# A change to a kernel

A Trainium2 kernel in Tile. Each change is traced through the code before it is run; then its result is given, and at the end why.

## The inputs

From the reference program:

~~~python
D_MODEL = 1024
BATCH = 1
SEQ = 512
DEPTH = 2
DEC_BATCH = 8
DEC_SEQ = 8
PAST_LEN = 4096
PAGE_SIZE = 128
N_META = 16
N_MIXERS = 2
N_LAYERS_A = (DEPTH + 1) // 2
N_LAYERS_B = DEPTH // 2
S5_WIDTH = D_MODEL
S5_GROUP = 16
S5_GROUPS = S5_WIDTH // S5_GROUP
S5_STATE = 64
RG_WIDTH = D_MODEL
RG_BLOCKS = 4
RG_BLOCK = RG_WIDTH // RG_BLOCKS
RG_CONV = 4
RG_C = 8.0
FF_WIDTH = 2816
FF_CONV = 3
DN_ALPHA = (2 * DEPTH) ** 0.25
DN_BETA = (8 * DEPTH) ** -0.25
LN_EPS = 1e-5
kernel_name = "s5_rglru_convffn_deepnorm_meta_step"
~~~

The reference program's inputs, by name, type and shape:

~~~text
x_prompt: float32 [1, 512, 1024]
x_sample: float32 [8, 8, 1024]
state_s5_re: float32 [1, 8, 64, 64]
state_s5_im: float32 [1, 8, 64, 64]
state_rg_h: float32 [1, 8, 1024]
state_rg_conv: float32 [1, 8, 3, 1024]
state_ffn_conv: float32 [2, 8, 2, 5632]
meta_tokens: float32 [16, 1024]
s5_w_in: float32 [1, 1024, 1024]
s5_lam_re: float32 [1, 64, 64]
s5_lam_im: float32 [1, 64, 64]
s5_log_step: float32 [1, 64]
s5_b_re: float32 [1, 64, 64, 16]
s5_b_im: float32 [1, 64, 64, 16]
s5_c_re: float32 [1, 64, 16, 64]
s5_c_im: float32 [1, 64, 16, 64]
s5_d: float32 [1, 1024]
s5_w_out: float32 [1, 1024, 2048]
rg_w_in: float32 [1, 1024, 2048]
rg_conv_w: float32 [1, 4, 1024]
rg_conv_b: float32 [1, 1024]
rg_w_gates: float32 [1, 4, 256, 512]
rg_b_gates: float32 [1, 2048]
rg_lam: float32 [1, 1024]
rg_w_out: float32 [1, 1024, 1024]
ffn_w_up: float32 [2, 1024, 5632]
ffn_conv_w: float32 [2, 3, 5632]
ffn_conv_b: float32 [2, 5632]
ffn_w_down: float32 [2, 2816, 1024]
ln_g: float32 [2, 2, 1024]
ln_b: float32 [2, 2, 1024]
~~~

## The kernel

This version passes the check below. Parts that the changes do not touch are left out, as marked.

~~~python
import math
from contextlib import ExitStack
import concourse.bass as bass
import concourse.tile as tile
from concourse import mybir
from concourse.masks import make_identity
F32 = mybir.dt.float32
F32R = mybir.dt.float32r
I32 = mybir.dt.int32
AF = mybir.ActivationFunctionType
ALU = mybir.AluOpType
P = 128
NT = 592
TP = 528
HALF = 296
C0 = 216
DM = 8
FT = 22
NP = 32
CH = 8
# ... lines 21 to 23 left out
EPS = 1e-5
MAGIC = 1.5 * 2.0 ** 23
GROUPS = ((0, 8), (8, 15), (15, 22))
AHEAD = (8, 15)
NQ = 4
# ... lines 29 to 36 stand in the diff
SM_COLS = dict(fcw=(0, 264), fcb=(264, 352), rcw=(352, 384), rcb=(384, 392), bg=(392, 408), lam=(408, 416),
               lng=(416, 448), lnb=(448, 480), h0=(480, 544), rhist=(544, 736))
SM_N = 736
def ffn_keys(l):
    keys = []
    up = lambda q: [("up", l, q), ("up", l, q + FT)]
    done = 0
    for g, (k0, k1) in enumerate(GROUPS):
# ... lines 45 to 56 left out
def trunk(tc, x, xn, s5p, s5bc, smp, fhist, w5i, w5o, wri, wrg, wro, wup, wdn, o_y, o_s5, o_rgh, o_rgc, o_ffc):
    nc = tc.nc
    V, G, A, T = nc.vector, nc.gpsimd, nc.scalar, nc.tensor
    with ExitStack() as ctx:
        cst = ctx.enter_context(tc.tile_pool(name="cst", bufs=1))
        wp = ctx.enter_context(tc.tile_pool(name="wp", bufs=1))
# ... lines 63 to 75 stand in the diff
                return w5i[key[1]], 8
            if kind == "s5out":
                return w5o[key[1]], 8
            if kind == "rgin":
                return wri[key[1]], 8
# ... lines 81 to 93 left out
        at = {"load": 0, "hi": 0, "conv": 0, "get": 0}
        def load(to):
            while at["load"] < min(to, len(keys)):
                src, kk = source(keys[at["load"]])
                t = wp.tile([P, 8, P], F32, tag="wraw", name="wraw", bufs=3)
                nc.sync.dma_start(t[:, 0:kk, :], src)
                raw[at["load"]] = (t, kk)
                at["load"] += 1
        def convert_hi(to):
            while at["hi"] < min(to, len(keys)):
                t, kk = raw[at["hi"]]
                hi = wp.tile([P, 8, P], F32R, tag="whi", name="whi", bufs=4)
                A.activation(hi[:, 0:kk, :], t[:, 0:kk, :], AF.Copy)
                ready[at["hi"]] = [hi, None]
                at["hi"] += 1
        def convert_lo(to, eng=V):
            while at["conv"] < min(to, len(keys)):
                t, kk = raw.pop(at["conv"])
                hi = ready[at["conv"]][0]
                lo = wp.tile([P, 8, P], F32R, tag="wlo", name="wlo", bufs=4)
                eng.tensor_tensor(lo[:, 0:kk, :], t[:, 0:kk, :], hi[:, 0:kk, :].bitcast(F32), op=ALU.subtract)
                ready[at["conv"]][1] = lo
                at["conv"] += 1
# ... lines 117 to 121 left out
        def weights(key, ahead=True, eng=V):
            i = at["get"]
            assert keys[i] == key, (keys[i], key)
            at["get"] += 1
            if ahead:
                pump(i + 5, i + 3, eng)
            return ready.pop(i)
        def mm3(out, w, k, xh, xl, start, stop):
            hi, lo = w
# ... lines 131 to 133 left out
        def part(ps, w, srcs, cols, k0=0, k1=None, first=True, last=True, wk=0):
            k1 = len(srcs) if k1 is None else k1
            into(ps[:, C0 + cols[0]:C0 + cols[1]], w, srcs, cols, k0, k1, first, last, wk)
        def into(out, w, srcs, cols, k0, k1, first, last, wk=0):
            c0, c1 = cols
# ... lines 139 to 141 left out
        def split(src, hi, lo, scols=slice(0, NT)):
# ... lines 143 to 148 left out
        sm = cst.tile([P, SM_N], F32, name="sm")
        smc = lambda n: sm[:, SM_COLS[n][0]:SM_COLS[n][1]]
# ... lines 151 to 153 left out
        rcb, bg, lam = smc("rcb"), smc("bg"), smc("lam")
        lng = smc("lng").rearrange("p (i m) -> p i m", m=DM)
        lnb = smc("lnb").rearrange("p (i m) -> p i m", m=DM)
        h0 = smc("h0").rearrange("p (m s) -> p m s", s=8)
# ... lines 158 to 186 stand in the diff
        def glu_part(m, h, k1, ahead=True):
            if m not in GW:
                GW[m] = (weights(("s5out", m), ahead), weights(("s5out", m + DM), ahead))
            ps, k0 = GL.pop((m, h), None) or (psum(), 0)
            c0, c1 = FULL[h]
            for i, w in enumerate(GW[m]):
                for k in range(k0, k1):
                    mm3(ps[:, 512 * i:512 * i + HALF], w, k, GY[k][0][:, c0:c1], GY[k][1][:, c0:c1], k == 0, k == DM - 1)
            GL[m, h] = ps, k1
# ... lines 196 to 202 stand in the diff
            bB = s5.tile([P, DM, 2, NQ * 16], F32, name="bB")
            col = lambda n: sp0[:, S5_COLS[n][0]:S5_COLS[n][1]]
            lre, lim, ls, dsk = col("lre"), col("lim"), col("ls"), col("dsk")
            sb = s5.tile([P, 2 * CH - 1, 16], F32, name="lagsb")
            G.memset(sb[:, 0:CH - 1, :], 0.0)
            diag = s5.tile([P, 16], F32, name="diag")
            G.tensor_copy(diag, ident[:, 0:16])
# ... lines 210 to 214 left out
            sel_a, sel_b = (s5.tile([P, NQ, 16, CH], F32, name=f"sel{n}") for n in range(2))
            for n in range(4):
                rows = slice(32 * n, 32 * n + 32)
                G.tensor_copy(sel_a[rows], ident[rows, rows].rearrange("p (i j) -> p i j", i=NQ)[:, :, None, :].to_broadcast(
                    [32, NQ, 16, CH]))
            for n in range(2):
                rows = slice(64 * n, 64 * n + 64)
                G.tensor_copy(sel_b[rows], ident[rows, rows].rearrange("p (i h) -> p i h", i=NQ)[:, :, :, None].to_broadcast(
                    [64, NQ, 16, CH]))
            apr, api, nai = (s5.tile([P, NP, CH + 1], F32, name=f"ap{n}") for n in range(3))
            G.memset(apr[:, :, 0:1], 1.0)
            G.memset(api[:, :, 0:1], 0.0)
# ... lines 227 to 246 stand in the diff
                cnt[0] += 1
                if shape is not None:
                    return s5.tile(shape, dt, name=f"sp{cnt[0]}")
# ... lines 250 to 338 stand in the diff
                t = wide()
                t1, t2 = (t[:, i, 0:64 * n].rearrange("p (q i h) -> p q i h", q=n, h=16) for i in range(2))
                qv = [v[:, NQ * a0:NQ * a1].rearrange("p (q i) -> p q i", i=NQ)[:, :, :, None].to_broadcast(shape)
                      for v in (qr, qi)]
                br, bi = (bB[:, a0:a1, a].rearrange("p q (i h) -> p q i h", h=16) for a in range(2))
                for (a, b, op), r in zip(((br, bi, ALU.subtract), (bi, br, ALU.add)), range(2)):
                    V.tensor_tensor(t1, a, qv[0], op=ALU.mult)
                    V.tensor_tensor(t2, b, qv[1], op=ALU.mult)
                    V.tensor_tensor(bb[:, a0:a1, r], t1, t2, op=op)
            sm8 = s5.tile([P, 2, NP, 8], F32, name="sm8")
            m8b = m8[:, :, None].to_broadcast([P, NP, 8])
            hold = s5.tile([P, NP, 2, 9], F32, name="hold")
            sxt = [s5.tile([P, 2, NQ, NK + 1], F32, name=f"sx{b}") for b in range(2)]
            for t in sxt:
                G.memset(t[:, :, :, 0:1], 0.0)
            U, XW, CC, BST, VV, BT, TOE = {}, {}, {}, {}, {}, {}, {}
# ... lines 355 to 377 stand in the diff
            def phases(a):
                n2 = 2 * NQ
                ph = s5.tile([P, NK, n2], I32, tag="ph", name="ph")
                V.tensor_copy(ph[:, 0, :], ph8[:, n2 * a:n2 * a + n2])
                n = 1
                while n < KP:
                    w = min(n, KP - n)
                    V.tensor_tensor(ph[:, n:n + w, :], ph[:, 0:w, :], ph[:, n - 1:n, :].to_broadcast([P, w, n2]),
                                    op=ALU.add)
                    n += w
                V.tensor_copy(ph[:, KP:NK, :], ph[:, 0:1, :].to_broadcast([P, NK - KP, n2]))
                pc = s5.tile([P, NK, n2], I32, tag="t", name="pc", bufs=4)
                V.tensor_tensor(pc.rearrange("p k q -> p (k q)"), ph.rearrange("p k q -> p (k q)"),
                                quarter.to_broadcast([P, NK * n2]), op=ALU.add)
                PH[a] = ph, pc
            def tables(a):
                for t, c in zip(PH.pop(a), (HALF, 0)):
                    for i in range(2):
                        A.activation(RES[2 * a + i][:, c:c + HALF].rearrange("p (q k) -> p q k", q=NQ),
                                     t[:, :, NQ * i:NQ * i + NQ].rearrange("p k i -> p i k"), AF.Sin,
                                     scale=2 * math.pi / 2.0 ** 32)
            def fetch_c(q):
                CC[q] = s5.tile([P, 256], F32, tag="bc", name="bc", bufs=2)
                nc.sync.dma_start(CC[q], s5bc[q, :, 128:384])
            def assemble(q):
                cc = CC[q].rearrange("p (a i g h) -> p a i g h", a=2, g=2, h=16)
                c = s5.tile([P, 2, NQ, 16], F32, tag="cq", name="cq", bufs=2)
                bst = bsts[q % 2]
                for g in range(2):
                    rows = slice(64 * g, 64 * g + 64)
                    A.activation(c[rows, 0], cc[rows, g, :, g, :], AF.Copy)
                    A.activation(c[rows, 1], cc[rows, 1 - g, :, g, :], AF.Copy, scale=-1.0)
                    for r in range(2):
# ... lines 411 to 417 stand in the diff
                A.activation(dst, pt[:, 0:n * P].rearrange("p (n s) -> p n s", n=n), AF.Copy)
            def turn_b(a0, a1):
# ... lines 420 to 445 stand in the diff
                sh = [P, NQ, CH, 16]
                for m, (a, b) in enumerate(((0, apr), (1, api), (0, nai), (1, apr))):
                    G.tensor_tensor(v[:, m], c[:, a, :, None, :].to_broadcast(sh),
# ... lines 449 to 455 stand in the diff
                for n in range(4):
                    for i in range(NQ):
                        T.matmul(pl[32 * i:32 * i + 32, 16:P], bst[:, n // 2, i, :],
                                 v[:, n, i, 0:CH - 1, :].rearrange("p d h -> p (d h)"), start=n == 0, stop=n == 3)
                BST[q] = pl
            def windows(q):
                pl = BST.pop(q)
                A.activation(sb[:, CH:2 * CH - 1, :].rearrange("p d h -> p (d h)"), pl[:, 16:P], AF.Copy)
# ... lines 464 to 466 left out
                src = bass.AP(tensor=sb.tensor, offset=sb.offset, ap=[sb.ap[0], [16, CH], [1, P]])
                nc.sync.dma_start(TOE[q].rearrange("g (h j) c -> (g h) j c", j=CH), src)
            def fetch_lags(q):
                lagged = s5.tile([P, NG, P], F32, tag="lagged", name="lagged", bufs=2)
                nc.sync.dma_start(lagged, TOE[q].rearrange("g p c -> p g c"))
                TOE[q] = lagged
            def decays(q):
                d0 = s5.tile([P, NQ, NK], F32, tag="d0", name="d0")
                A.activation(d0, m8[:, NQ * q:NQ * q + NQ, None].to_broadcast([P, NQ, NK]), AF.Copy)
                G.memset(d0[:, :, 0:1], 0.0)
                G.memset(d0[:, :, KP:NK], 0.0)
# ... lines 478 to 493 stand in the diff
                cs_ = RES[q].rearrange("p (a t) -> p a t", a=2)
                a, b = (v[:, None, :].to_broadcast(both) for v in ST.pop(q))
                m1, m2 = wide(), wide()
                V.tensor_tensor(m1, a, cs_, op=ALU.mult)
                V.tensor_tensor(m2, b, cs_, op=ALU.mult)
                V.tensor_tensor(m1[:, 0], m1[:, 0], m2[:, 1], op=ALU.add)
                V.tensor_tensor(m1[:, 1], m2[:, 0], m1[:, 1], op=ALU.subtract)
                v = m1.rearrange("p a (q k) -> p a q k", q=NQ)[:, :, :, KP:NK]
# ... lines 502 to 506 left out
            def turned(q):
# ... lines 508 to 513 left out
                quad = lambda t: t.rearrange("p (q k) -> p q k", q=NQ)
                V.tensor_tensor(sx[:, 0, :, 1:NK + 1], quad(m2[:, 0]), quad(m3[:, 1]), op=ALU.subtract)
                V.tensor_tensor(sx[:, 1, :, 1:NK + 1], quad(m2[:, 1]), quad(m3[:, 0]), op=ALU.add)
            def ends(q):
                sx, n = sxt[q % 2], slice(NQ * q, NQ * q + NQ)
                A.activation(hold[:, n].rearrange("p n r s -> p r n s"), sx[:, :, :, KP:NK + 1], AF.Copy)
                A.activation(sx[:, :, :, KP:NK], sp1[:, :, n, :], AF.Copy)
# ... lines 521 to 547 stand in the diff
            def residual(m0, m1):
                for m in range(m0, m1):
                    nc.sync.dma_start(RES[m], xn[m])
            def split_gy(q, eng=V):
                GY[q] = hlpair()
                gy = RES[q].rearrange("p (j k) -> p k j", j=CH)
# ... lines 554 to 666 stand in the diff
            return [(wk.tile([P, NT], F32R, tag="hb", name="hi", bufs=16),
                     wk.tile([P, NT], F32R, tag="hb", name="lo", bufs=16)) for _ in range(DM)]
        def stat(tag):
            return wk.tile([P, NT], F32, tag=tag, name=tag)
        class Norm:
            def __init__(self, i, scale=1.0):
                self.i, self.eps = i, scale * EPS
# ... lines 674 to 765 left out
        def skewed(ms, prod, evac, norm, cols, hl, nxt, n, cuts, plan, slots=None, out=None, tail=4):
# ... lines 767 to 837 left out
        def whole(slots, m, cols):
            ps = psum()
# ... lines 840 to 848 left out
        def glu_prod(m, h, k0, k1, ahead=True):
            if (m, h) == (1, 0):
                pump(16, 14)
            glu_part(m, h, k1, ahead)
        def glu_evac(m, h):
            ps = GL.pop((m, h))[0]
            cs_ = slice(HALF * h, HALF * h + HALF)
            t = tmp()
            A.activation(t[:, cs_], ps[:, 512:512 + HALF], AF.Tanh, scale=0.5)
# ... lines 858 to 865 stand in the diff
                        {"late": lambda: (A.activation(scr, scr, AF.Tanh), convert_hi(at["conv"] + 2)),
                         0: [lambda: convert_lo(at["hi"], G)], 1: [0], 3: [1],
                         5: [lambda: convert(at["conv"] + 1, G)]}, tail=2)
        def ffn(l, *args):
            with tc.tile_pool(name=f"ff{l}", bufs=1) as fp:
                return ffn_in(fp, l, *args)
        def ffn_in(fp, l, HL, u0, d0, i_norm, hl_out, opened, nxt, out):
# ... lines 873 to 878 left out
            th = fp.tile([P, 2 * FT, 8], F32, name="th")
# ... lines 880 to 886 left out
            def conv(m):
                ps, _ = ups.pop(m)
# ... lines 889 to 975 left out
        V.tensor_tensor(uu, al, lam, op=ALU.min)
        _, uu = expm1(wk, uu, [P, DM], "sp")
        A.activation(l1, uu, AF.Ln, bias=1.0)
        V.tensor_scalar(e1, l1, -1.0, None, op0=ALU.mult)
        ey, _ = expm1(wk, e1, [P, DM], "spn")
        sp2, sp4 = sc("sp2", DM), sc("sp4", DM)
        V.scalar_tensor_tensor(uu, ey, 1.0, uu, op0=ALU.add, op1=ALU.mult)
        V.tensor_tensor(uu, uu, ey, op=ALU.add)
        V.tensor_tensor(l1, l1, uu, op=ALU.add)
        V.tensor_scalar(al, al, 0.0, None, op0=ALU.max)
        V.tensor_tensor(l1, l1, al, op=ALU.add)
        V.tensor_scalar(sp2, l1, 2.0, None, op0=ALU.mult)
        V.tensor_scalar(sp4, l1, -4.0, None, op0=ALU.mult)
        bgh = sc("bgh", 2 * DM)
        V.tensor_scalar(bgh, bg, 0.5, None, op0=ALU.mult)
# ... lines 991 to 994 left out
        G.tensor_tensor(hc, rh, wb(0, 3), op=ALU.mult)
# ... lines 996 to 1002 left out
        rg = rgs.enter_context(tc.tile_pool(name="rg", bufs=1))
        YH, XC, GT = [], {}, {}
# ... lines 1005 to 1092 left out
        held, slots = {}, {}
        def ro_prod(m, h, k0, k1, ahead=True):
# ... lines 1095 to 1144 left out
    s5p = np.concatenate([
        state(a["s5_lam_re"][0]), state(a["s5_lam_im"][0]),
        state(np.repeat(a["s5_log_step"][0][:, None], 64, 1)), dsk,
        state(s0[0]), state(s0[1]), stacked(*s0).reshape(P, -1)], 1)
# ... lines 1149 to 1153 left out
    s5bc = np.concatenate([b, c], 2)
# ... lines 1155 to 1158 left out
    smp = np.concatenate([
        flat(chan(a["ffn_conv_w"]).transpose(0, 1, 3, 2)),
        flat(chan(a["ffn_conv_b"])),
        flat(chan(a["rg_conv_w"][0]).transpose(0, 2, 1)),
        flat(chan(a["rg_conv_b"][0])), flat(chan(a["rg_b_gates"][0])), flat(chan(a["rg_lam"][0])),
        flat(chan(a["ln_g"])), flat(chan(a["ln_b"])),
# ... lines 1165 to 1177 left out
    arrays, args = {}, []
# ... lines 1179 to 1183 left out
        args.append(nc.dram_tensor(n, s, F32, kind="ExternalOutput").ap())
# ... lines 1185 to 1188 left out
    s5 = r["o_s5"].reshape(2, 64, 2 * NP, 9).transpose(0, 3, 2, 1)
# ... lines 1190 to 1196 left out
~~~

## The check

Each version is built for the chip and then run in the instruction-level simulator with its race detector on. The run must end, and the outputs must be finite and agree with the reference within bounds. A version can fail by a data race, a semaphore race, a deadlock, NaN or inf, wrong values, a read of memory that it has not written, or a refusal by the build. The simulator fills memory that was never written with NaN and refuses most reads of bytes that still belong to an earlier tile. Tile gives a tile its slot at its first write; tiles of one tag take their slots in the order in which the code first writes them, while other ready work may be reordered; a deadlock over slots is found when the kernel is built. The race detector takes semaphore waits and drains, with what follows from them, as order. Queue order serves between TensorE's matmuls and transposes, except in the row-tile case below; on another engine it does not order a compute instruction's write after an earlier compute instruction's read, whatever the distance. It also counts as data races, when nothing orders them, two engines on one PSUM bank and 32-partition quadrant, reads included; two matmuls from different row tiles of one tiling mode into one bank and quadrant; and two Pool instructions in which different Q7 cores both read or both write the same 16 partitions, the cores being counted from each operand's start partition. A wait on an engine's compute instruction covers its earlier compute instructions. Most reads of SBUF or PSUM bytes last written under another tensor's name are refused, padding included.

## Change 1, to the kernel above

~~~diff
--- before.py
+++ after.py
@@ -29,8 +29,7 @@
 NG = 2 * NQ
 SHARED = (2, 5, 7)
 CENTER = 4
-PJ0 = 3
-YPROJ = (1,)
+PJ0 = 5
 S5_COLS = dict(lre=(0, 32), lim=(32, 64), ls=(64, 96), dsk=(96, 104), sre=(104, 360), sim=(360, 616),
                sst=(616, 1128))
 S5_N0, S5_N = 104, 1128
@@ -63,13 +62,13 @@
         hlp = ctx.enter_context(tc.tile_pool(name="hlp", bufs=1))
         rp = ctx.enter_context(tc.tile_pool(name="rp", bufs=1))
         RES = [rp.tile([P, NT], F32, name=f"res{m}") for m in range(DM)]
-        pp0 = ctx.enter_context(tc.tile_pool(name="pp0", bufs=1, space=bass.MemoryType.PSUM))
+        pp = ctx.enter_context(tc.tile_pool(name="pp", bufs=1, space=bass.MemoryType.PSUM))
         order = [0, 1, 2, 3]
         def psum(i=None):
             i = order[0] if i is None else i
             order.remove(i)
             order.append(i)
-            return (pp if i else pp0).tile([P, 1024], F32, tag=f"mm{i}", name="mm")
+            return pp.tile([P, 1024], F32, tag=f"mm{i}", name="mm")
         def source(key):
             kind = key[0]
             if kind == "s5in":
@@ -158,29 +157,48 @@
         def hlpair():
             return (hlp.tile([P, NT], F32R, tag="hl", name="hi", bufs=16),
                     hlp.tile([P, NT], F32R, tag="hl", name="lo", bufs=16))
-        def expm1(pool, src, shape, name, both=True):
+        def expm1_steps(pool, src, shape, name, both=True):
             def t(tag, dt=F32):
                 return pool.tile(shape, dt, tag=f"ex_{tag}_{shape[1]}", name=f"{name}_{tag}")
             c, n, r, q, i = t("c"), t("n"), t("r"), t("q"), t("i", I32)
             V.tensor_scalar(c, src, -87.0, 88.0, op0=ALU.max, op1=ALU.min)
+            yield
             V.tensor_scalar(n, c, 1.4426950408889634, MAGIC, op0=ALU.mult, op1=ALU.add)
+            yield
             V.tensor_scalar(n, n, MAGIC, None, op0=ALU.subtract)
+            yield
             V.scalar_tensor_tensor(r, n, -0.693359375, c, op0=ALU.mult, op1=ALU.add)
+            yield
             V.scalar_tensor_tensor(r, n, 2.12194440e-4, r, op0=ALU.mult, op1=ALU.add)
+            yield
             V.tensor_scalar(q, r, 1.0 / math.factorial(8), None, op0=ALU.mult)
+            yield
             for d in range(7, 0, -1):
                 V.scalar_tensor_tensor(q, q, 1.0 / math.factorial(d), r, op0=ALU.add, op1=ALU.mult)
+                yield
             V.tensor_scalar(i, n, 127.0, 8388608.0, op0=ALU.add, op1=ALU.mult)
+            yield
             s = i.bitcast(F32)
             ex = pool.tile(shape, F32, name=f"{name}_ex")
             V.scalar_tensor_tensor(ex, q, 1.0, s, op0=ALU.add, op1=ALU.mult)
+            yield
             if not both:
                 return None, ex
             V.tensor_tensor(q, q, s, op=ALU.mult)
+            yield
             V.tensor_scalar(c, s, 1.0, None, op0=ALU.subtract)
+            yield
             res = pool.tile(shape, F32, name=f"{name}_em1")
             V.tensor_tensor(res, q, c, op=ALU.add)
+            yield
             return res, ex
+        def expm1(*args):
+            g = expm1_steps(*args)
+            while True:
+                try:
+                    next(g)
+                except StopIteration as end:
+                    return end.value
         FULL = ((0, HALF), (HALF, NT))
         HX = [hlpair() for _ in range(DM)]
         GY, GL, GW = [None] * DM, {}, {}
@@ -196,7 +214,6 @@
         with ExitStack() as c5:
             dp = c5.enter_context(tc.tile_pool(name="dp", bufs=1, space=bass.MemoryType.DRAM))
             s5 = c5.enter_context(tc.tile_pool(name="s5", bufs=1))
-            sp = c5.enter_context(tc.tile_pool(name="sp", bufs=1, space=bass.MemoryType.PSUM))
             sp0 = s5.tile([P, S5_N0], F32, name="sp0")
             nc.sync.dma_start(sp0, s5p[:, 0:S5_N0])
             sp1 = s5.tile([P, 2, NP, 8], F32, name="sp1")
@@ -227,20 +244,11 @@
             def wide():
                 return s5.tile([P, 2, HALF], F32, tag="t", name="t", bufs=4)
             stage = [RES[k] if k < 4 else wide().rearrange("p a t -> p (a t)") for k in range(DM)]
-            for h in (0, 1):
-                for k in range(DM):
-                    c = slice(HALF * h, HALF * h + HALF)
-                    t = stage[k][:, c]
-                    nc.sync.dma_start(t, x[k, :, c])
-                    if k == 0:
-                        load(h + 1)
-                        convert_hi(h + 1)
-                        convert_lo(h + 1)
-                    A.activation(HX[k][0][:, c], t, AF.Copy)
-                    V.tensor_tensor(HX[k][1][:, c], t, HX[k][0][:, c].bitcast(F32), op=ALU.subtract)
-            nc.sync.dma_start(bB, s5bc[:, :, 0:128].rearrange("q p (a c) -> p q a c", a=2))
-            nc.sync.dma_start(sp1, s5p[:, S5_COLS["sre"][0]:S5_COLS["sim"][1]].rearrange(
-                "p (r n s) -> p r n s", r=2, s=8))
+            def split_x(k, h):
+                c = slice(HALF * h, HALF * h + HALF)
+                nc.sync.dma_start(stage[k][:, c], x[k, :, c])
+                A.activation(HX[k][0][:, c], stage[k][:, c], AF.Copy)
+                V.tensor_tensor(HX[k][1][:, c], stage[k][:, c], HX[k][0][:, c].bitcast(F32), op=ALU.subtract)
             S = [P, NP]
             cnt = [0]
             def small(shape=None, dt=F32):
@@ -250,89 +258,94 @@
                 n, slots = cnt[0], NT // NP
                 v = RES[DM - 1 - n // slots][:, NP * (n % slots):NP * (n % slots) + NP]
                 return v if dt == F32 else v.bitcast(dt)
-            def tt(a, b, op, out=None):
-                out = small() if out is None else out
-                V.tensor_tensor(out, a, b, op=op)
-                return out
-            _, step = expm1(s5, ls, S, "step", False)
-            rl = tt(lre, step, ALU.mult)
-            em1, mag = expm1(s5, rl, S, "mag")
-            th = tt(lim, step, ALU.mult)
-            nt_, r = small(), small()
-            V.tensor_scalar(nt_, th, 1.0 / (2 * math.pi), MAGIC, op0=ALU.mult, op1=ALU.add)
-            V.tensor_scalar(nt_, nt_, MAGIC, None, op0=ALU.subtract)
-            c1 = 6.28125
-            c2 = 1.9340515136718750e-3
-            c3 = 2 * math.pi - c1 - c2
-            V.scalar_tensor_tensor(r, nt_, -c1, th, op0=ALU.mult, op1=ALU.add)
-            V.scalar_tensor_tensor(r, nt_, -c2, r, op0=ALU.mult, op1=ALU.add)
-            V.scalar_tensor_tensor(r, nt_, -c3, r, op0=ALU.mult, op1=ALU.add)
-            ph1, ph2, ph4, ph8 = small(None, I32), small(None, I32), small(None, I32), small(S, I32)
-            V.tensor_scalar(ph1, r, 2.0 ** 31 / math.pi, 2147483520.0, op0=ALU.mult, op1=ALU.min)
-            V.tensor_tensor(ph2, ph1, ph1, op=ALU.add)
-            V.tensor_tensor(ph4, ph2, ph2, op=ALU.add)
-            V.tensor_tensor(ph8, ph4, ph4, op=ALU.add)
-            hh, z = small(), small()
-            V.tensor_scalar(hh, r, 0.5, None, op0=ALU.mult)
-            tt(hh, hh, ALU.mult, z)
-            sn, cs = small(), small()
-            V.tensor_scalar(sn, z, 1.0 / math.factorial(13), None, op0=ALU.mult)
-            for d in (11, 9, 7, 5, 3):
-                V.scalar_tensor_tensor(sn, sn, (-1.0) ** ((d - 1) // 2) / math.factorial(d), z, op0=ALU.add, op1=ALU.mult)
-            V.scalar_tensor_tensor(sn, sn, 1.0, hh, op0=ALU.add, op1=ALU.mult)
-            V.tensor_scalar(cs, z, 1.0 / math.factorial(12), None, op0=ALU.mult)
-            for d in (10, 8, 6, 4, 2):
-                V.scalar_tensor_tensor(cs, cs, (-1.0) ** (d // 2) / math.factorial(d), z, op0=ALU.add, op1=ALU.mult)
-            V.tensor_scalar(cs, cs, 1.0, None, op0=ALU.add)
-            omc, sth, cth = small(), small(), small()
-            V.scalar_tensor_tensor(omc, sn, 2.0, sn, op0=ALU.mult, op1=ALU.mult)
-            V.scalar_tensor_tensor(sth, sn, 2.0, cs, op0=ALU.mult, op1=ALU.mult)
-            V.tensor_scalar(cth, omc, -1.0, 1.0, op0=ALU.mult, op1=ALU.add)
-            nr, ni = tt(em1, cth, ALU.mult), tt(mag, sth, ALU.mult)
-            tt(nr, omc, ALU.subtract, nr)
-            den = tt(lre, lre, ALU.mult)
-            t0 = tt(lim, lim, ALU.mult)
-            tt(den, t0, ALU.add, den)
-            V.reciprocal(den, den)
-            V.tensor_scalar(apr[:, :, 1], nr, 1.0, None, op0=ALU.add)
-            V.tensor_copy(api[:, :, 1], ni)
-            qr, qi = small(S), small(S)
-            tt(nr, lre, ALU.mult, qr)
-            tt(ni, lim, ALU.mult, t0)
-            tt(qr, t0, ALU.add, qr)
-            tt(qr, den, ALU.mult, qr)
-            tt(ni, lre, ALU.mult, qi)
-            tt(nr, lim, ALU.mult, t0)
-            tt(qi, t0, ALU.subtract, qi)
-            tt(qi, den, ALU.mult, qi)
-            tc_ = small([P, NP, CH // 2])
-            def cmul(a, n, o0):
-                shape = [P, NP, n]
-                ar, ai = (v[:, :, a:a + 1].to_broadcast(shape) for v in (apr, api))
-                xr, xi = (v[:, :, 1:1 + n] for v in (apr, api))
-                outr, outi = (v[:, :, o0:o0 + n] for v in (apr, api))
-                t = tc_[:, :, 0:n]
-                tt(ai, xi, ALU.mult, t)
-                tt(ar, xr, ALU.mult, outr)
-                tt(outr, t, ALU.subtract, outr)
-                tt(ai, xr, ALU.mult, t)
-                tt(ar, xi, ALU.mult, outi)
-                tt(outi, t, ALU.add, outi)
-            cmul(1, 1, 2)
-            cmul(2, 2, 3)
-            cmul(4, 4, 5)
-            V.tensor_scalar(nai, api, -1.0, None, op0=ALU.mult)
-            m8 = tt(mag, mag, ALU.mult, small(S))
-            tt(m8, m8, ALU.mult, m8)
-            tt(m8, m8, ALU.mult, m8)
+            ph8, qr, qi, m8 = small(S, I32), small(S), small(S), small(S)
             quarter = small([P, 1], I32)
             V.memset(quarter, 1 << 30)
+            tc_ = small([P, NP, CH // 2])
+            def tt(a, b, op, out):
+                V.tensor_tensor(out, a, b, op=op)
+            def parameters():
+                _, step = yield from expm1_steps(s5, ls, S, "step", False)
+                rl, th = small(), small()
+                yield tt(lre, step, ALU.mult, rl)
+                yield tt(lim, step, ALU.mult, th)
+                nt_, r = small(), small()
+                yield V.tensor_scalar(nt_, th, 1.0 / (2 * math.pi), MAGIC, op0=ALU.mult, op1=ALU.add)
+                yield V.tensor_scalar(nt_, nt_, MAGIC, None, op0=ALU.subtract)
+                c1 = 6.28125
+                c2 = 1.9340515136718750e-3
+                c3 = 2 * math.pi - c1 - c2
+                yield V.scalar_tensor_tensor(r, nt_, -c1, th, op0=ALU.mult, op1=ALU.add)
+                yield V.scalar_tensor_tensor(r, nt_, -c2, r, op0=ALU.mult, op1=ALU.add)
+                yield V.scalar_tensor_tensor(r, nt_, -c3, r, op0=ALU.mult, op1=ALU.add)
+                hh, z = small(), small()
+                yield V.tensor_scalar(hh, r, 0.5, None, op0=ALU.mult)
+                yield tt(hh, hh, ALU.mult, z)
+                sn, cs = small(), small()
+                yield V.tensor_scalar(sn, z, 1.0 / math.factorial(13), None, op0=ALU.mult)
+                for d in (11, 9, 7, 5, 3):
+                    yield V.scalar_tensor_tensor(sn, sn, (-1.0) ** ((d - 1) // 2) / math.factorial(d), z,
+                                                 op0=ALU.add, op1=ALU.mult)
+                yield V.scalar_tensor_tensor(sn, sn, 1.0, hh, op0=ALU.add, op1=ALU.mult)
+                yield V.tensor_scalar(cs, z, 1.0 / math.factorial(12), None, op0=ALU.mult)
+                for d in (10, 8, 6, 4, 2):
+                    yield V.scalar_tensor_tensor(cs, cs, (-1.0) ** (d // 2) / math.factorial(d), z,
+                                                 op0=ALU.add, op1=ALU.mult)
+                yield V.tensor_scalar(cs, cs, 1.0, None, op0=ALU.add)
+                omc, sth, cth = small(), small(), small()
+                yield V.scalar_tensor_tensor(omc, sn, 2.0, sn, op0=ALU.mult, op1=ALU.mult)
+                yield V.scalar_tensor_tensor(sth, sn, 2.0, cs, op0=ALU.mult, op1=ALU.mult)
+                yield V.tensor_scalar(cth, omc, -1.0, 1.0, op0=ALU.mult, op1=ALU.add)
+                em1, mag = yield from expm1_steps(s5, rl, S, "mag")
+                nr, ni = small(), small()
+                yield tt(em1, cth, ALU.mult, nr)
+                yield tt(mag, sth, ALU.mult, ni)
+                yield tt(nr, omc, ALU.subtract, nr)
+                yield V.tensor_scalar(apr[:, :, 1], nr, 1.0, None, op0=ALU.add)
+                yield V.tensor_copy(api[:, :, 1], ni)
+                def cmul(a, n, o0):
+                    shape = [P, NP, n]
+                    ar, ai = (v[:, :, a:a + 1].to_broadcast(shape) for v in (apr, api))
+                    xr, xi = (v[:, :, 1:1 + n] for v in (apr, api))
+                    outr, outi = (v[:, :, o0:o0 + n] for v in (apr, api))
+                    t = tc_[:, :, 0:n]
+                    yield tt(ai, xi, ALU.mult, t)
+                    yield tt(ar, xr, ALU.mult, outr)
+                    yield tt(outr, t, ALU.subtract, outr)
+                    yield tt(ai, xr, ALU.mult, t)
+                    yield tt(ar, xi, ALU.mult, outi)
+                    yield tt(outi, t, ALU.add, outi)
+                yield from cmul(1, 1, 2)
+                yield from cmul(2, 2, 3)
+                yield from cmul(4, 4, 5)
+                for r_, t in enumerate((apr, api)):
+                    A.activation(apw[:, :, r_], t[:, :, 0:CH].rearrange("p (q i) j -> p q i j", i=NQ), AF.Copy)
+                ph1, ph2, ph4 = small(None, I32), small(None, I32), small(None, I32)
+                yield V.tensor_scalar(ph1, r, 2.0 ** 31 / math.pi, 2147483520.0, op0=ALU.mult, op1=ALU.min)
+                yield V.tensor_tensor(ph2, ph1, ph1, op=ALU.add)
+                yield V.tensor_tensor(ph4, ph2, ph2, op=ALU.add)
+                yield V.tensor_tensor(ph8, ph4, ph4, op=ALU.add)
+                den, t0 = small(), small()
+                yield tt(lre, lre, ALU.mult, den)
+                yield tt(lim, lim, ALU.mult, t0)
+                yield tt(den, t0, ALU.add, den)
+                yield V.reciprocal(den, den)
+                yield tt(nr, lre, ALU.mult, qr)
+                yield tt(ni, lim, ALU.mult, t0)
+                yield tt(qr, t0, ALU.add, qr)
+                yield tt(qr, den, ALU.mult, qr)
+                yield tt(ni, lre, ALU.mult, qi)
+                yield tt(nr, lim, ALU.mult, t0)
+                yield tt(qi, t0, ALU.subtract, qi)
+                yield tt(qi, den, ALU.mult, qi)
+                yield V.tensor_scalar(nai, api, -1.0, None, op0=ALU.mult)
+                yield tt(mag, mag, ALU.mult, m8)
+                yield tt(m8, m8, ALU.mult, m8)
+                yield tt(m8, m8, ALU.mult, m8)
             bb = s5.tile([P, DM, 2, NQ, 16], F32, name="bb")
             bT = bB.rearrange("p q a c -> p q (a c)")
             aT = s5.tile([P, DM // 2, P], F32, name="aT")
             apw = RES[4][:, 0:512].rearrange("p (q r i j) -> p q r i j", q=DM, r=2, i=NQ)
-            for r, t in enumerate((apr, api)):
-                A.activation(apw[:, :, r], t[:, :, 0:CH].rearrange("p (q i) j -> p q i j", i=NQ), AF.Copy)
             def bbar(a0, a1):
                 n = a1 - a0
                 shape = [P, n, NQ, 16]
@@ -355,23 +368,21 @@
             UT, UD, GD, PJ, PH, D0, ST = {}, {}, {}, {}, {}, {}, {}
             def by_group(dram):
                 return dram.rearrange("c t -> (c t)").rearrange("(g p k) -> p g k", g=NG, k=NK)
-            def project(m, h, ahead=False):
+            def project(m, h):
                 if h == 0:
-                    UT[m] = (weights(("s5in", m), ahead), s5.tile([P, NT], F32, tag="ut", name="ut", bufs=2))
-                    if m in YPROJ:
-                        PJ[m] = [sp.tile([P, 512], F32, tag="y", name="y", bufs=2) for _ in range(2)]
-                    else:
-                        t = pp0.tile([P, 1024], F32, tag="mm0", name="mm")
-                        PJ[m] = [t[:, 0:512], t[:, 512:1024]]
+                    UT[m] = (weights(("s5in", m), False), s5.tile([P, NT], F32, tag="ut", name="ut", bufs=2))
                 w, ut = UT[m]
                 c0, c1 = FULL[h]
-                ps = PJ[m][h][:, 0:HALF]
+                ps = psum(3 if m < PJ0 and h else 0)[:, 0:HALF]
                 for k in range(DM):
                     mm3(ps, w, k, HX[k][0][:, c0:c1], HX[k][1][:, c0:c1], k == 0, k == DM - 1)
-                A.activation(ut[:, c0:c1], ps, AF.Copy)
+                PJ[m, h] = ps
+            def projected(m, h):
+                c0, c1 = FULL[h]
+                A.activation(UT[m][1][:, c0:c1], PJ.pop((m, h)), AF.Copy)
                 if h == 1:
                     UD[m] = dp.tile([P, NT], F32, name=f"ud{m}")
-                    nc.scalar.dma_start(UD[m], ut)
+                    nc.scalar.dma_start(UD[m], UT[m][1])
             def fetch_u(q):
                 U[q] = s5.tile([P, NG, NK], F32, tag="u", name="u", bufs=3)
                 nc.sync.dma_start(U[q], by_group(UD.pop(q)))
@@ -411,7 +422,7 @@
                         A.activation(bst[rows, r, :, 16 * g:16 * g + 16], bb[rows, q, r], AF.Copy)
                 CC[q] = c
             def turn(dst, srcs):
-                pt = sp.tile([P, 512], F32, tag="tr", name="tr", bufs=2)
+                pt = psum(2)
                 for n, s_ in enumerate(srcs):
                     T.transpose(pt[:, n * P:(n + 1) * P], s_, ident)
                 n = len(srcs)
@@ -420,26 +431,26 @@
                 turn(bT[:, a0:a1], [bb[:, q].rearrange("p r i h -> p (r i h)") for q in range(a0, a1)])
             def flip_b(q):
                 BT[q] = s5.tile([P, 3, NQ * P], F32, tag="bt", name="bt")
-                pt = [sp.tile([P, 512], F32, tag="tr", name="tr", bufs=2) for _ in range(2)]
+                pt = psum(0).rearrange("p (r c) -> p r c", r=2)
                 for i in range(NQ):
                     for r in range(2):
                         rows = slice(64 * r, 64 * r + 64)
-                        T.matmul(pt[r][:, i * P:(i + 1) * P], sel_b[rows, i].rearrange("p h j -> p (h j)"),
+                        T.matmul(pt[:, r, i * P:(i + 1) * P], sel_b[rows, i].rearrange("p h j -> p (h j)"),
                                  bT[rows, q, :], start=True, stop=True)
-                A.activation(BT[q][:, 0], pt[0], AF.Copy)
-                A.activation(BT[q][:, 1], pt[1], AF.Copy)
-                A.activation(BT[q][:, 2], pt[1], AF.Copy, scale=-1.0)
-            def operators(q):
-                b3 = BT.pop(q)
-                XW[q] = s5.tile([P, 2, 2, NQ * P], F32, tag="xw", name="xw")
-                pt = [sp.tile([P, 512], F32, tag="tr", name="tr", bufs=2) for _ in range(2)]
+                A.activation(BT[q][:, 0:2], pt, AF.Copy)
+                A.activation(BT[q][:, 2], pt[:, 1], AF.Copy, scale=-1.0)
+            def spread(q):
+                XW[q] = pt = psum(2).rearrange("p (r c) -> p r c", r=2)
                 for i in range(NQ):
                     for r in range(2):
                         rows = slice(32 * (q % 2 * 2 + r), 32 * (q % 2 * 2 + r) + 32)
-                        T.matmul(pt[r][:, i * P:(i + 1) * P], sel_a[rows, i].rearrange("p h j -> p (h j)"),
+                        T.matmul(pt[:, r, i * P:(i + 1) * P], sel_a[rows, i].rearrange("p h j -> p (h j)"),
                                  aT[rows, q // 2, :], start=True, stop=True)
+            def operators(q):
+                b3, pt = BT.pop(q), XW[q]
+                XW[q] = s5.tile([P, 2, 2, NQ * P], F32, tag="xw", name="xw")
                 for r, part in enumerate((b3[:, 0:2], b3[:, 0:3:2])):
-                    V.tensor_tensor(XW[q][:, r], part, pt[r][:, None, :].to_broadcast([P, 2, NQ * P]), op=ALU.mult)
+                    V.tensor_tensor(XW[q][:, r], part, pt[:, r:r + 1, :].to_broadcast([P, 2, NQ * P]), op=ALU.mult)
             def carries(q):
                 c = CC[q]
                 VV[q] = v = s5.tile([P, 4, NQ, CH, 16], F32, tag="v", name="v", bufs=2)
@@ -449,7 +460,7 @@
                                     b[:, NQ * q:NQ * q + NQ, 1:CH + 1, None].to_broadcast(sh), op=ALU.mult)
             def lags(q):
                 v, c, bst = VV[q], CC.pop(q), bsts[q % 2]
-                pl = sp.tile([P, 512], F32, tag="tr", name="tr", bufs=2)
+                pl = psum(2)
                 for n in range(2):
                     for i in range(NQ):
                         T.matmul(pl[32 * i:32 * i + 32, 0:16], bst[:, n, i, :], c[:, n, i, :], start=n == 0, stop=n == 1)
@@ -478,16 +489,16 @@
                 D0[q] = d0
             def states(q):
                 u, x_ = U[q], XW.pop(q)
-                pb = []
-                for n, terms in (("br", (x_[:, 0, 0], x_[:, 1, 1])), ("bi", (x_[:, 1, 0], x_[:, 0, 1]))):
-                    ps = sp.tile([P, 512], F32, tag=n, name=n, bufs=1)
+                pb, pt = [], psum(1)
+                for n, terms in enumerate(((x_[:, 0, 0], x_[:, 1, 1]), (x_[:, 1, 0], x_[:, 0, 1]))):
+                    ps = pt[:, 512 * n:512 * n + HALF]
                     for i in range(NQ):
                         for t, w in enumerate(terms):
                             for g in range(2):
                                 T.matmul(ps[64 * g:64 * g + 64, NK * i:NK * i + NK],
                                          w[:, P * i + 64 * g:P * i + 64 * g + 64], u[:, 2 * i + g, :],
                                          start=t == 0, stop=t == 1)
-                    pb.append(ps[:, 0:HALF])
+                    pb.append(ps)
                 ST[q] = pb
             both = [P, 2, HALF]
             def scans(q):
@@ -521,27 +532,28 @@
             def outputs(q):
                 v, toe, u, sx = VV.pop(q), TOE.pop(q), U.pop(q), sxt[q % 2]
                 gu = s5.tile([P, NG, NK], F32, tag="gu", name="gu", bufs=2)
-                ps = [sp.tile([P, 512], F32, tag="y", name="y", bufs=2) for _ in range(2)]
+                pt = psum(3)
+                ps = [pt[:, 512 * g:512 * g + HALF] for g in range(2)]
                 at_ = lambda g, i: ps[g][:, NK * i:NK * i + NK]
-                for g in range(2):
-                    for i in range(NQ):
-                        T.matmul(at_(g, i), toe[:, 2 * i + g, :], u[:, 2 * i + g, :], start=i == 0, stop=False,
-                                 skip_group_check=True)
                 for i in range(NQ):
                     for m in range(4):
                         for g in range(2):
                             rows = slice(64 * g, 64 * g + 64)
                             T.matmul(at_(g, i), v[rows, m, i].rearrange("p d h -> p (d h)"), sx[rows, m // 2, i, 0:NK],
-                                     start=False, stop=m == 3, skip_group_check=True)
+                                     start=i + m == 0, stop=False, skip_group_check=True)
+                for i in range(NQ):
+                    for g in range(2):
+                        T.matmul(at_(g, i), toe[:, 2 * i + g, :], u[:, 2 * i + g, :], start=False, stop=True,
+                                 skip_group_check=True)
                 gv = gu.rearrange("p (i g) k -> p i g k", g=2)
                 for g in range(2):
-                    A.activation(gv[:, :, g, :], ps[g][:, 0:HALF].rearrange("p (i k) -> p i k", i=NQ), AF.Gelu_apprx_tanh)
+                    A.activation(gv[:, :, g, :], ps[g].rearrange("p (i k) -> p i k", i=NQ), AF.Gelu_apprx_tanh)
                 GD[q] = dp.tile([P, NT], F32, name=f"gd{q}")
                 nc.scalar.dma_start(by_group(GD[q]), gu)
             def fetch_gy(q):
                 gd = by_group(GD.pop(q)).rearrange("(j h) g k -> g h j k", j=CH)
                 for g in range(NG):
-                    nc.sync.dma_start(RES[q][16 * g:16 * g + 16, :].rearrange("p (j k) -> p j k", j=CH), gd[g])
+                    (nc.sync, nc.scalar)[g % 2].dma_start(RES[q][16 * g:16 * g + 16, :].rearrange("p (j k) -> p j k", j=CH), gd[g])
             def run(f, q, *a):
                 if 0 <= q < DM:
                     f(q, *a)
@@ -554,113 +566,167 @@
                 hi, lo = (t.rearrange("p (k j) -> p k j", j=CH) for t in GY[q])
                 A.activation(hi, gy, AF.Copy)
                 eng.tensor_tensor(lo, gy, hi.bitcast(F32), op=ALU.subtract)
-            fetch_c(0)
-            fetch_c(1)
-            phases(0)
-            bbar(0, 2)
-            for m in range(PJ0):
-                for h in (0, 1):
-                    project(m, h, True)
-            nc.sync.dma_start(sm, smp)
+            ahead = parameters()
+            def some(n):
+                for _ in range(n):
+                    next(ahead, None)
+            def convert_next():
+                convert_hi(at["conv"] + 1)
+                convert_lo(at["conv"] + 1)
             proj = [(m, h) for m in range(PJ0, DM) for h in (0, 1)]
             def project_next():
                 if proj:
-                    project(*proj.pop(0))
-            def more_weights():
-                if at["get"] < DM:
-                    load(min(at["get"] + 4, DM + 4))
-                    convert_hi(at["get"] + 2)
-                    convert_lo(at["hi"])
+                    project(*proj[0])
+            def projected_next():
+                if proj:
+                    projected(*proj.pop(0))
             with tc.manual_schedule():
+                some(24)
+                for k in range(DM):
+                    split_x(k, 0)
+                    if k == 0:
+                        load(1)
+                        convert_next()
+                    some(2)
+                    if k == 3:
+                        load(2)
+                project(0, 0)
+                convert_next()
+                for k in range(DM):
+                    split_x(k, 1)
+                    some(3)
+                nc.sync.dma_start(bB, s5bc[:, :, 0:128].rearrange("q p (a c) -> p q a c", a=2))
+                nc.sync.dma_start(sp1, s5p[:, S5_COLS["sre"][0]:S5_COLS["sim"][1]].rearrange(
+                    "p (r n s) -> p r n s", r=2, s=8))
+                load(3)
+                fetch_c(0)
+                fetch_c(1)
+                load(4)
+                projected(0, 0)
+                project(0, 1)
+                convert_next()
+                projected(0, 1)
+                load(5)
+                project(1, 0)
+                projected(1, 0)
+                some(40)
+                project(1, 1)
+                convert_next()
+                projected(1, 1)
+                some(200)
+                bbar(0, 2)
+                project(2, 0)
                 turn(aT, [apw[:, 2 * n:2 * n + 2].rearrange("p q r i j -> p (q r i j)") for n in range(DM // 2)])
+                projected(2, 0)
                 turn_b(0, 2)
+                convert_next()
+                load(6)
+                project(2, 1)
+                projected(2, 1)
+                phases(0)
                 flip_b(0)
+                spread(0)
+                operators(0)
+                project(3, 0)
+                projected(3, 0)
+                fetch_u(0)
+                fetch_u(1)
                 tables(0)
-                operators(0)
-                fetch_u(0)
                 assemble(0)
+                G.tensor_tensor(sm8[:, 0], sp1[:, 0], m8b, op=ALU.mult)
+                G.tensor_tensor(sm8[:, 1], sp1[:, 1], m8b, op=ALU.mult)
                 carries(0)
+                decays(0)
+                project(3, 1)
+                projected(3, 1)
+                nc.sync.dma_start(sm, smp)
+                fetch_c(2)
+                convert_next()
+                bbar(2, 5)
                 flip_b(1)
                 assemble(1)
-                decays(0)
-                G.tensor_tensor(sm8[:, 0], sp1[:, 0], m8b, op=ALU.mult)
-                G.tensor_tensor(sm8[:, 1], sp1[:, 1], m8b, op=ALU.mult)
-                phases(1)
-                tables(1)
-                bbar(2, 5)
                 turn_b(2, 5)
+                project(4, 0)
+                projected(4, 0)
+                project(4, 1)
+                projected(4, 1)
                 for s in range(DM):
                     last = s == DM - 1
-                    run(fetch_gy, s - 2)
-                    run(fetch_u, s + 1)
+                    if s:
+                        run(fetch_u, s + 1)
+                        run(fetch_c, s + 2)
+                    load(min(at["conv"] + 3, 12))
                     states(s)
                     scans(s)
                     if last:
                         lags(s)
                         windows(s)
-                        fetch_lags(s)
                     else:
+                        project_next()
+                        spread(s + 1)
                         operators(s + 1)
-                        project_next()
+                        projected_next()
                     run(ends, s - 1)
                     run(outputs, s - 1)
+                    run(fetch_gy, s - 2)
                     turned(s)
-                    run(carries, s + 1)
                     if not last:
+                        run(carries, s + 1)
                         lags(s)
                         windows(s)
-                        fetch_lags(s)
-                        decays(s + 1)
-                    run(fetch_c, s + 2)
-                    run(assemble, s + 2)
-                    run(flip_b, s + 2)
-                    project_next()
-                    more_weights()
+                    fetch_lags(s)
+                    if at["conv"] < 12:
+                        convert_next()
                     if s == 0:
+                        phases(1)
+                        tables(1)
                         phases(2)
                         tables(2)
                         bbar(5, 8)
-                        turn_b(5, 8)
                         phases(3)
                         tables(3)
-                    if s == 4:
-                        load(10)
-                    if s == 5:
-                        split_gy(0)
-                        convert_hi(10)
-                        convert_lo(10)
-                        split_gy(1)
-                        load(12)
-                        glu_part(0, 0, 2, False)
+                        turn_b(5, 8)
+                    run(flip_b, s + 2)
+                    run(assemble, s + 2)
+                    run(decays, s + 1)
+                    project_next()
+                    projected_next()
+                    run(split_gy, s - 3)
                     if s == 6:
-                        split_gy(2)
-                        split_gy(3)
+                        GL[0, 0] = psum(0), 0
                         glu_part(0, 0, 4, False)
-                        convert_hi(12)
-                    if last:
-                        convert_lo(12)
-                        split_gy(4)
-                        residual(0, 2)
                 a, b = DM - 2, DM - 1
+                if at["conv"] < 12:
+                    convert_next()
+                glu_part(0, 0, 5, False)
+                GL[0, 1] = psum(1), 0
+                glu_part(0, 1, 5, False)
+                ends(b)
+                split_gy(a - 1)
                 fetch_gy(a)
-                ends(b)
+                residual(0, 4)
                 outputs(b)
                 load(15)
-                split_gy(5)
-                residual(2, 4)
+                GL[1, 0] = psum(2), 0
+                glu_part(1, 0, 6, False)
                 glu_part(0, 0, 6, False)
+                glu_part(0, 1, 6, False)
+                fetch_gy(b)
                 split_gy(a)
-                fetch_gy(b)
+                GL[1, 1] = psum(3), 0
+                glu_part(1, 1, 6, False)
+                for m in range(2):
+                    for h in range(2):
+                        glu_part(m, h, b, False)
                 st = s5.tile([P, NP, 2, 9], F32, tag="gu", name="st", bufs=2)
                 for r in range(2):
                     for g in range(2):
                         A.activation(st[64 * r:64 * r + 64, :, g, :], hold[64 * g:64 * g + 64, :, r, :], AF.Copy)
                 nc.sync.dma_start(o_s5, st.rearrange("p n g s -> p (n g) s"))
-                residual(4, 6)
+                residual(4, 7)
                 split_gy(b)
-                residual(6, 8)
+                residual(7, 8)
         wk = ctx.enter_context(tc.tile_pool(name="wk", bufs=1))
-        pp = ctx.enter_context(tc.tile_pool(name="pp", bufs=1, space=bass.MemoryType.PSUM))
         def tmp():
             return wk.tile([P, NT], F32, tag="tmp", name="tmp", bufs=11)
         def hltiles():
@@ -858,8 +924,6 @@
             V.scalar_tensor_tensor(t[:, cs_], t[:, cs_], 1.0, ps[:, 0:HALF], op0=ALU.add, op1=ALU.mult)
             V.scalar_tensor_tensor(RES[m][:, cs_], RES[m][:, cs_], 2.0 * ALPHA, t[:, cs_], op0=ALU.mult, op1=ALU.add)
             norm.add(m, FULL[h])
-        glu_part(0, 1, 6, False)
-        glu_part(1, 0, 6, False)
         HL1 = hltiles()
         up_first = lambda l: [("up", l, m) for m in (0, FT, 1)]
         opened = skewed(list(range(DM)), glu_prod, glu_evac, norm, FULL, HL1, up_first(0), DM, (4, 4),
~~~

### Trace

1. Hunks in order.
 - Constants: `PJ0` becomes 5 and `YPROJ` goes.
 - PSUM: `pp0` becomes `pp`, with tags mm0 to mm3; pool `sp` (y, tr, br, bi) is removed, and so is the late `pp`.
 - `expm1` becomes the generator `expm1_steps` plus a wrapper.
 - x staging becomes `split_x`; the parameter arithmetic becomes the generator `parameters`, with `small` slices in RES[7] and RES[6] and `apw` in RES[4].
 - `project` is split into `project`/`projected`, using psum(0) and psum(3).
 - `turn`, `spread` and `lags` use psum(2), `flip_b` psum(0), `states` psum(1), `outputs` psum(3), with its two matmul passes swapped.
 - `fetch_gy` alternates the sync and scalar queues.
 - The schedule is rewritten, `GL` is seeded with named slots, and two `glu_part` calls before `skewed` go.

2. PSUM space. Each [P,1024] F32 tile is 4 KiB, two banks. Four tags make 8 banks, exactly the 16 KiB. Before, mm0 took 2, y 2, tr 2, br 1 and bi 1. With `sp` gone the total fits. No printed name still uses `sp`, `pp0` or `YPROJ`.

3. Does the generator finish before its results are read? `expm1_steps` with both=False yields 6+7+1+1 = 15 times. `rl`, `th`, the two `nt_`, the three `r`, `hh` and `z` bring it to 24, matching `some(24)`. The sine and cosine chains end at 38, omc/sth/cth at 41, "mag" adds 18 for 59, nr/ni 62, apr/api 64, three `cmul` 82, phases 86, den 90, qr/qi 98, nai 99, m8 102. The calls give 24+16+24+40 = 104 before `some(200)`. `bbar(0, 2)`, `turn(aT, ...)` and `phases(0)` all come later. The loop variable was renamed `r_`, so `r` survives to `ph1`. The wrapper returns `end.value`, the (res, ex) pair.

4. `small` slots: six shaped calls use counts 1 to 6, then rl to t0 use 7 to 24. 592//32 = 18 per RES tile, so RES[7] and RES[6] only. `stage` uses RES[0..3] and four `t` tiles; `apw` is RES[4]. No overlap. `tables(3)` overwrites RES[6..7] in s=0, after every small has been consumed; the long-lived ph8, qr, qi, m8, quarter are separate tiles.

5. Could the weight rings block? wraw has 3 slots, whi and wlo 4.
 - Before the loop: load 1 conv 1, load 2 conv 2, load 3, load 4 (slot of raw 0, converted), conv 3, load 5, conv 4, conv 5 (whi slot of weight 0, last read by `project(0, 1)`, already issued), load 6, conv 6 (slot of weight 1, after `project(1, 1)`).
 - s=0: `load(9)` needs raw 3, 4, 5 converted, which they are. `project_next` takes weight 5, with conv 6. The end converts index 6.
 - s=1 takes weight 6 with conv 7; s=2 takes weight 7 with conv 8. Index 8 goes into weight 4's slot, after `project(4, 1)`.
 - s=5 converts index 11 into weight 7's slot, its reads issued in s=2. conv is then 12 and `at["conv"] < 12` stops.
 - s=6 `glu_part(0, 0, 4, False)` takes indices 8 and 9; `glu_part(1, 0, ...)` takes 10 and 11. `load(15)` uses three freed raws. No cycle. The state entering `skewed` is again load 15, conv 12.

6. PSUM reuse in queue order.
 - psum(2): aT, turn_b(0,2), spread(0), turn_b(2,5), then lags(s) each iteration and spread(s+1) in all but the last, and at the end `GL[1, 0]`. `operators` empties spread before lags; `windows` empties lags before the next spread; turn_b(5,8) follows windows(0).
 - psum(0): each `project` is emptied by its `projected` before flip_b(s+2) or the next project; flip_b evacuates inside itself. The last user before `GL[0, 0] = psum(0), 0` at s=6 is flip_b(7) at s=5.
 - psum(1): scans(7) reads states(7) before `GL[0, 1]` writes.
 - psum(3): outputs(7) evacuates by Gelu before `GL[1, 1]`. The final `order` is 0,1,2,3, the order in which skewed would consume them.

7. Row tiles and accumulation. Within one call of `spread` or `flip_b`, index r selects both the row tile and the bank (512 fp32 each), so no bank sees two row tiles in that call. In `outputs`, g selects rows and bank together. The first write has `start=i + m == 0`, which clears the whole bank's bits over four quadrants. Later i find clear bits and overwrite, then accumulate; the full-K `toe` pass adds afterwards. The Trainium skill's PSUM page gives exactly this rule for first_mm. The sum is unchanged apart from order. A 64-row tile and a full-K matmul belong to different tiling modes, and TensorE queue order holds between them.

8. Operand shapes. `BT[q][:, 0:2]` is [128,2,512], as is `pt`. ACT reading two banks at once is permitted: the advanced-details page of the Trainium skill states multi-bank reads. `operators` broadcasts `pt[:, r:r + 1, :]` to [128,2,512], with one PSUM input beside SBUF `part`. `ps[g]` is 296 = 4×74 columns, all written before being read.

9. Other tags. u (3): fetch_u(3) at s=2 needs outputs(0), done in s=1. bc (2): fetch_c(2) follows assemble(0). cq (2): assemble(2) follows lags(0). v (2): carries(s+1) follows outputs(s-1). d0, bt and xw (1 each) are written after scans(s), operators(s+1) and states(s) respectively. ut (2): written in `projected`, after the DMA of m-2. ph: phases(n) follows tables(n-1). `t`: the staged tiles end at split_x(7, 1), before bbar. Nothing requires a later instruction of its own queue.

10. GY reuses HX slots: does split_gy(0) precede the last project? proj has six entries, two per s, so (7,1) is issued at s=2; `run(split_gy, s - 3)` starts at s=3. fetch_gy(0) is at s=2, after turned(0). At s=6, GY[0..3] exist; the 5-deep parts need GY[4] (s=7), the 6-deep `split_gy(a - 1)`, the 7-deep `split_gy(a)`. k=7 remains for skewed, after split_gy(7).

11. fetch_gy on the scalar queue: its source DMA GD[s-2] was issued an iteration earlier. Eight DMAs write disjoint 16-partition strips, with waits made by Tile. At the tail, fetch_gy(b) follows outputs(b), and no ACT instruction needed by that DMA lies behind it.

12. `skewed` is left out, and now starts with four parts at k0=7 rather than three at 6. `glu_part` resumes from k0 through `GL.pop`, and skewed's first fresh slot would be psum(0), held by (0,0), the first consumed. Nothing printed contradicts this.

13. Weighing: no certain fault appears. The riskiest access is the held GL accumulators in the shared four-slot PSUM ring, closed by `i = order[0] if i is None else i` with the final order 0,1,2,3. What remains is uncertainty in skewed and in the manual schedule's handling. The forecast is a pass.

Verdict before the run: it passes the check (chance of passing: 77 in 100).

### Result

The version deadlocked.

~~~text
DeadlockException: Deadlock detected!
Tile sp1_143 (needed by I-418, InstCustomDveAnt from kernel.py::327) is waiting for a slot of tag 'sp1' (without tag= or offset=, a tile's tag is its name) of pool 's5' (bufs=1); all of that tag's slots are held by sp1_109.
Tile bc_665 (needed by I-666, InstDMACopy from kernel.py::412) is waiting for a slot of tag 'bc' (without tag= or offset=, a tile's tag is its name) of pool 's5' (bufs=2); all of that tag's slots are held by bc_327, bc_329.
If the tiles on a line above must be live at the same time, raise bufs= for their tag or give some of them another tag.
  line 1249, in kernel: with tile.TileContext(nc) as tc:
~~~

## Trying a fix

The first line names the fault. Line 327, counted from the diff, is `V.tensor_tensor(ph8, ph4, ph4, op=ALU.add)`, I-418. `small` names a shaped tile `sp{cnt[0]}`; the change allocates `ph8` first, so it becomes `sp1`, tile sp1_143. The state tile in pool `s5` is also named `sp1` (sp1_109), and with `bufs=1` this tag has one slot. `ends` still reads the state tile in every iteration, after `phases` has read `ph8`, so the slot cannot be freed. Before, `ph8` was the eighth call. The second line follows: `fetch_c(2)` (bc_665) needs `assemble(0)`, which needs `bb`, whose `qr` and `qi` come behind I-418 in the manual schedule. A repair must give both tiles their own tags. A distinct prefix in `small` separates all its tiles from `sp0` and `sp1`; more slots would only hide the clash of names.

~~~diff
--- before.py
+++ after.py
@@ -255,5 +255,5 @@
                 cnt[0] += 1
                 if shape is not None:
-                    return s5.tile(shape, dt, name=f"sp{cnt[0]}")
+                    return s5.tile(shape, dt, name=f"par{cnt[0]}")
                 n, slots = cnt[0], NT // NP
                 v = RES[DM - 1 - n // slots][:, NP * (n % slots):NP * (n % slots) + NP]
~~~

With names `par1` to `par6`, `ph8` no longer waits for the state tile, the vector queue proceeds, and `assemble(0)` frees the first `bc` slot. The cost is one small separate slot, about 128 bytes per partition beside the state tile. A recount of the `wraw`, `whi`, `bc` and `t` rings finds no second cycle. The risk is a fault in the rest of the new schedule or in the left-out `skewed`, which the build had not yet reached. Chance of passing: 77 in 100.

The patched version passed the check.

The run confirms that the new prefix removes the deadlock and that the check finds no second fault behind it; the patched version was not run on a chip. The patch cures the fault for the check. It adds no order and keeps the whole change, for one 128-byte slot per partition. One wording is false: `ends` does not read the state tile in "every iteration", since `run(ends, s - 1)` does nothing at `s` = 0. "A repair must give both tiles their own tags" is stricter than the message, which also offers a larger `bufs=`; a second slot of tag `sp1` would cost the size of the state tile.

## Why change 1 failed

The deciding rule stands in the message: without `tag=` or `offset=`, a tile's tag is its name, so two tiles of one name in one pool share its slots. Before the change the order of the calls kept the generated name apart from the fixed one.

The wait closes into a cycle. The DMA into the state tile comes after 64 generator steps; `ph8` is first written by step 86, inside `some(40)`. The readers that would free the slot come later: the `sm8` products need `m8`, and `ends` needs `ph8` through `phases` and `tables`.

On a chip. The build stops while the instructions are being ordered, so no program exists and nothing reaches a chip.

The trace in hindsight. Step 4 went wrong. It counted correctly that "six shaped calls use counts 1 to 6", then closed with "ph8, qr, qi, m8, quarter are separate tiles" without forming the names that those counts make, the first of which was already taken in pool `s5`.

In the earlier kernel `rl`, `th`, `nt_`, `r`, `ph1`, `ph2` and `ph4` took counts 1 to 7, so `ph8` was `sp8`.

Step 9, "Other tags", listed only some tags and left `sp1` out. Its close, "Nothing requires a later instruction of its own queue", is false: the vector write of `ph8` waits for Pool and scalar reads that themselves need later vector instructions. Its clearance of `bc` holds once `assemble(0)` can be reached, as in the patched version.

Step 6 also spoke of each `project` under psum(0); `psum(3 if m < PJ0 and h else 0)` sends the second halves of tiles 0 to 4 to psum(3). That did not cause this failure. The generator counts in step 3 and the slice counts in step 4 agree with the code.

To carry over. When a change reorders calls that build tile names from a counter, write out each generated name and compare it with the fixed names in the same pool, since a tile with neither `tag=` nor `offset=` takes its name as its tag. For any match that leaves the tag short of slots, check whether an access to the tile that holds the slot must wait for the new tile's first write, through data or through the order of a manual schedule.
